# A change to a kernel

A Trainium2 kernel in Tile. Each change is traced through the code before it is run; then its result is given, and at the end why.

## The inputs

From the reference program:

~~~python
D_MODEL = 2048
BATCH = 1
SEQ = 256
DEPTH = 1
PLE_DIM = 256
N_HEADS = 16
HEAD_DIM = 128
D_ATTN = N_HEADS * HEAD_DIM
D_RNN = ((4 * D_MODEL // 3 + 255) // 256) * 256
N_RNN_BLOCKS = 16
RNN_BLOCK = D_RNN // N_RNN_BLOCKS
CONV_WIDTH = 4
LRU_C = 8.0
D_FF = ((8 * D_MODEL + 3 * 256 - 1) // (3 * 256)) * 256
Q_BLOCK = 128
EPS = 1e-6
IN_WIDTHS = (D_RNN, D_RNN, D_ATTN, D_ATTN, D_ATTN, D_MODEL, D_MODEL)
D_IN = sum(IN_WIDTHS)
IN_SPLIT_POINTS = tuple(int(v) for v in np.cumsum(IN_WIDTHS)[:-1])
DEPTH_2 = 2
D_MIX = D_MODEL
A_HEADS = 4
A_HEAD_DIM = 128
A_QK_HALF = A_HEAD_DIM // 2
D_A = A_HEADS * A_HEAD_DIM
B_HEADS = 8
B_HEAD_DIM = 128
D_B = B_HEADS * B_HEAD_DIM
DILATED_PATTERNS = ((128, 1), (512, 4), (2048, 16))
D_C = D_MIX - D_A - D_B
CONV_WIDTH_2 = 31
BLOCK = 128
N_BUCKETS = 32
MAX_DISTANCE = 2048
N_ATTN_HEADS = A_HEADS + B_HEADS
ALPHA = (2 * DEPTH_2) ** 0.25
BETA = (8 * DEPTH_2) ** -0.25
EPS_2 = 1e-5
D_IN_2 = sum(IN_SIZES)
def setup_inputs(seed=0):
    out = dict(first_inputs(seed))
    for name, value in second_inputs(seed + 1).items():
        if name != "x":
            out[name + "_2"] = value
    return out
def setup_inputs(seed=0):
    import zlib
    import numpy as np
    out = dict(_drawn_inputs(seed))
    spreads = {}
    factors = {'g_mix': 5.259,
     'b_rg_a': 8.0,
     'b_rg_x': 8.0,
     'q_gain': 8.0,
     'k_gain': 8.0,
     'g_ffn': 4.262,
     'g_ple': 27.907,
     'diff_lambda_2': 6.755,
     'diff_head_gain_2': 43.367,
     'conv_b_2': 8.0,
     'conv_ln_g_2': 41.856,
     'conv_ln_b_2': 38.124}
    for name, (base, spread) in spreads.items():
        noise = np.random.default_rng([zlib.crc32(name.encode()), seed]).standard_normal(out[name].shape)
        drawn = base * np.exp(spread * noise) if base else spread * noise
        out[name] = __import__('jax').numpy.asarray(drawn.astype(out[name].dtype))
    for name, factor in factors.items():
        out[name] = (out[name] * factor).astype(out[name].dtype)
    return out
~~~

## The kernel

This version passes the check below.

~~~python
import math
from collections import deque
from contextlib import ExitStack, nullcontext
import numpy as np
import concourse.bass as bass
from concourse import mybir
from concourse._compat import with_exitstack
F32 = mybir.dt.float32
F32R = mybir.dt.float32r
AF = mybir.ActivationFunctionType
OP = mybir.AluOpType
AX = mybir.AxisListType
T = 256
D = 2048
KD = D // 128
D_RNN = 2816
KR = D_RNN // 128
RNN_BLOCK = 176
H1 = 16
D_FF = 5632
KF = D_FF // 128
EPS = 1e-6
EPS_2 = 1e-5
LRU_C = 8.0
DEPTH_2 = 2
A_H, B_H = 4, 8
TAPS = 31
ALPHA = (2 * DEPTH_2) ** 0.25
N_BUCKETS = 32
MAX_DISTANCE = 2048
NEG = -1e30
G = 8
LA = 3
WARM = 9
NW = 14
N_CHUNKS = 7852
NT = -(-N_CHUNKS // G)
COL_XR, COL_GR, COL_Q, COL_K, COL_V, COL_GA, COL_GB = 0, 22, 44, 60, 76, 92, 108
C2_AQ, C2_AK, C2_AV, C2_AG = 0, 4, 8, 12
C2_BQ, C2_BK, C2_BV, C2_BG = 16, 24, 32, 40
C2_CU, C2_CGLU, C2_CG = 48, 52, 56
VW = 512
VEC = {}
def _vec_layout():
    at = 0
    for name, n in (
        ("g_mix", KD), ("conv_w", 4 * KR), ("conv_b", KR), ("b_rg_a", KR), ("b_rg_x", KR),
        ("lru_lambda", KR), ("q_gain", 1), ("k_gain", 1), ("g_ffn", KD), ("g_ple", KD),
        ("head_gain0", 1), ("head_gain1", 1), ("dw0", 4 * TAPS), ("dw1", 4 * TAPS),
        ("cb0", 4), ("cb1", 4), ("clg0", 4), ("clg1", 4), ("clb0", 4), ("clb1", 4),
        ("ln0", 2 * KD), ("ln1", 2 * KD), ("lam0", 256), ("lam1", 256),
    ):
        VEC[name] = (at, n)
        at += n
    return at
NV = _vec_layout()
def rg_span(m):
    lo = (m * 128) // RNN_BLOCK * RNN_BLOCK
    hi = min(((m * 128 + 127) // RNN_BLOCK + 1) * RNN_BLOCK, D_RNN)
    return range(lo // 128, (hi - 1) // 128 + 1)
@with_exitstack
def hybrid_kernel(ctx, tc, wst, xin, pin, vec, cst, relb, onehot, out, order):
    nc = tc.nc
    V, S, PE = nc.vector, nc.scalar, nc.tensor
    fix = ctx.enter_context(tc.tile_pool(name="fix", bufs=1))
    pool = ctx.enter_context(tc.tile_pool(name="pool", bufs=1))
    wp = ctx.enter_context(tc.tile_pool(name="wp", bufs=1))
    ps = ctx.enter_context(tc.tile_pool(name="ps", bufs=1, space=bass.MemoryType.PSUM))
    dram = ctx.enter_context(tc.tile_pool(name="dram", bufs=1, space=bass.MemoryType.DRAM))
    ctx.enter_context(tc.manual_schedule(engines={mybir.EngineType.PE}))
    SETS = {AF.Ln: "natural_log_exp_and_others", AF.Exp: "natural_log_exp_and_others",
            AF.Sigmoid: "sigmoid_and_others", AF.Tanh: "sigmoid_and_others",
            AF.Silu: "silu_and_others", AF.Sqrt: "sqrt_and_others",
            AF.Gelu_apprx_tanh: "gelu_apprx_tanh_and_others"}
    epoch = {"set": None, "ins": []}
    after = mybir.DependencyInfo(mybir.DependencyClass.NoSync, mybir.DependencyReason.DATA)
    def act(o, i, func, **kw):
        if func not in SETS:
            return S.activation(o, i, func, **kw)
        if SETS[func] != epoch["set"]:
            p = S.preload_act_table_set(SETS[func]).ins
            for q in epoch["ins"]:
                tc.add_manual_dep(p, q.name, after, reason="table order")
            epoch["set"], epoch["ins"] = SETS[func], [p]
        r = S.activation(o, i, func, **kw)
        tc.add_manual_dep(r.ins, epoch["ins"][0].name, after, reason="table order")
        epoch["ins"].append(r.ins)
        return r
    uid = [0]
    def nm(s):
        uid[0] += 1
        return f"{s}_{uid[0]}"
    def slot(dt=F32, cols=512):
        return pool.tile([128, cols], dt, name=nm("c"), tag="c", bufs=51)
    halves = {}
    def ct(key="t"):
        if key in halves:
            return halves.pop(key)[:, 256:512]
        t = halves[key] = slot()
        return t[:, 0:256]
    def alone(key):
        halves.pop(key, None)
    def hl(w, n=256):
        return w[:, 0:n], w[:, n:2 * n]
    def wt(cols=384, dt=F32):
        return pool.tile([128, cols], dt, name=nm("w"), tag="w", bufs=NW)
    def st(cols=2):
        return pool.tile([128, cols], F32, name=nm("s"), tag="s", bufs=24)
    def pm(cols=256):
        return ps.tile([128, cols], F32, name=nm("pm"), tag="mm", bufs=4)
    def pa(cols=512):
        return ps.tile([128, cols], F32, name=nm("pa"), tag="at", bufs=2)
    def pst(cols=512):
        return ps.tile([128, cols], F32, name=nm("pst"), tag="st", bufs=2)
    x = fix.tile([128, KD, T], F32, name="x")
    sv = fix.tile([128, NV], F32, name="sv")
    cs = fix.tile([128, 640], F32, name="cs")
    gm = fix.tile([128, KD], F32, name="gm")
    ident = cs[:, 0:128]
    negtri = cs[:, 128:256]
    maskneg = cs[:, 256:640]
    onesD = fix.tile([128, 128], F32, name="onesD")
    ones5 = fix.tile([128, 128], F32, name="ones5")
    ones1 = fix.tile([128, 128], F32, name="ones1")
    negones = fix.tile([128, 128], F32, name="negones")
    e6 = fix.tile([128, 1], F32, name="e6")
    e5 = fix.tile([128, 1], F32, name="e5")
    one = fix.tile([128, 1], F32, name="one")
    for t, val in ((onesD, 1.0 / D), (ones5, 1.0 / 512), (ones1, 1.0 / 128), (negones, -1.0),
                   (e6, EPS), (e5, EPS_2), (one, 1.0)):
        V.memset(t, val)
    eps_t = {EPS: e6, EPS_2: e5}
    def vcol(name, j=0):
        at, n = VEC[name]
        assert j < n
        return sv[:, at + j:at + j + 1]
    hi_t, lo_t = {}, {}
    state = {"prep": LA + 1}
    def prep(t, between=lambda: None):
        raw = wp.tile([128, G * 128], F32, name=nm("raw"), tag="raw", bufs=LA + 2)
        mid = 0 if t else G * 64
        if mid:
            nc.sync.dma_start(raw[:, :mid], wst[t, :, :mid])
            nc.sync.dma_start(gm, vec[:, 0:KD])
            nc.sync.dma_start(x[:, 0:2], xin[:, 0:2])
        nc.sync.dma_start(raw[:, mid:], wst[t, :, mid:])
        if 0 < t < KD // 2:
            nc.sync.dma_start(x[:, 2 * t:2 * t + 2], xin[:, 2 * t:2 * t + 2])
        h = wp.tile([128, G * 128], F32R, name=nm("whi"), tag="whi", bufs=LA + 1)
        lo = wp.tile([128, G * 128], F32R, name=nm("wlo"), tag="wlo", bufs=LA + 1)
        n = 2 if t < 2 else 1
        for j in range(n):
            if j:
                between()
            s = slice(j * G * 128 // n, (j + 1) * G * 128 // n)
            with tc.high_priority() if t >= KD // 2 else nullcontext():
                act(h[:, s], raw[:, s], AF.Copy)
                V.tensor_tensor(lo[:, s], raw[:, s], h[:, s].bitcast(F32), op=OP.subtract)
        hi_t[t], lo_t[t] = h, lo
    def wnext(key, kr, mc, n=1):
        i = len(order)
        t, c = divmod(i, G)
        assert c + n <= G
        while state["prep"] <= min(t + LA, NT - 1):
            prep(state["prep"])
            state["prep"] += 1
        for j in range(n):
            order.append((key, kr, mc + j))
        for old in [o for o in hi_t if o < t]:
            del hi_t[old], lo_t[old]
        s = slice(c * 128, (c + n) * 128)
        return hi_t[t][:, s], lo_t[t][:, s]
    def mm3(o, w, a, first, last):
        wh, wl = w
        n = o.shape[-1]
        if n == 512:
            PE.matmul(o, wh, a[:, 0:512], start=first, stop=False)
            PE.matmul(o[:, 256:512], wl, a[:, 0:256], start=False, stop=last)
        else:
            PE.matmul(o, wh, a[:, 0:n], start=first, stop=False)
            PE.matmul(o, wh, a[:, n:2 * n], start=False, stop=False)
            PE.matmul(o, wl, a[:, 0:n], start=False, stop=last)
    def joined(o, key, by=None, t=None, urgent=True):
        t = ct(key) if t is None else t
        with tc.high_priority() if urgent else nullcontext():
            act(t, o[:, 256:512], AF.Copy)
            V.tensor_tensor(t, o[:, 0:256], t, op=OP.add)
            if by is not None:
                V.tensor_tensor(t, t, by, op=OP.mult)
        return t
    def add_to(y, o):
        V.tensor_tensor(y, o[:, 256:512], y, op=OP.add)
        V.tensor_tensor(y, o[:, 0:256], y, op=OP.add)
    sides = deque()
    def nothing():
        pass
    def side(n=1):
        for _ in range(n):
            if sides:
                sides.popleft()()
    def flush():
        while sides:
            sides.popleft()()
    def proj(key, mc, ops, krs=None, cols=512, hooks={}, o=None):
        o = pm(cols) if o is None else o
        krs = list(krs if krs is not None else range(len(ops)))
        for j, (kr, a) in enumerate(zip(krs, ops)):
            if j in hooks:
                hooks[j]()
            mm3(o, wnext(key, kr, mc), a, j == 0, j == len(ops) - 1)
        return o
    def proj4(keys, ops, cols=512, hooks={}):
        os = [pm(cols) if j < 3 else pa(cols) for j in range(len(keys))]
        ws = [wnext(key, 0, mc) for key, mc in keys]
        if cols == 512:
            parts = [(slice(0, 256), 0, 0), (slice(256, 512), 0, 1), (slice(256, 512), 1, 0)]
        else:
            parts = [(slice(0, cols), i, j) for i, j in ((0, 0), (0, 1), (1, 0))]
        n = min(cols, 256) if cols == 512 else cols
        for p, (to, i, j) in enumerate(parts):
            for o, w in zip(os, ws):
                PE.matmul(o[:, to], w[i], ops[0][:, j * n:(j + 1) * n], start=p == 0, stop=False)
        for kr in range(1, KD - 2):
            if kr in hooks:
                hooks[kr]()
            for o, (key, mc) in zip(os, keys):
                mm3(o, wnext(key, kr, mc), ops[kr], False, False)
        for o, (key, mc) in zip(os, keys):
            for kr in range(KD - 2, KD):
                mm3(o, wnext(key, kr, mc), ops[kr], False, kr == KD - 1)
        return os
    def vproj(key, mc, ops, scale_cols, sides_between=True):
        os = [pm(512) for _ in range(2)]
        for kr, a in enumerate(ops):
            ah, al = hl(a)
            wh, wl = wnext(key, kr, mc, 4)
            first, last = kr == 0, kr == len(ops) - 1
            for b, o in enumerate(os):
                tb = slice(b * 128, (b + 1) * 128)
                PE.matmul(o, ah[:, tb], wh, start=first, stop=False)
                PE.matmul(o, ah[:, tb], wl, start=False, stop=False)
                PE.matmul(o, al[:, tb], wh, start=False, stop=last)
            if sides_between and kr % 4 == 3:
                side()
        v = []
        for b, o in enumerate(os):
            t = slot()
            if scale_cols is None:
                act(t, o, AF.Copy)
            else:
                act(t, o, AF.Copy, scale=scale_cols[:, b:b + 1])
            v.append([t[:, j * 128:(j + 1) * 128] for j in range(4)])
        return v
    def split(src):
        w = slot(F32R)
        h, lo = hl(w)
        act(h, src, AF.Copy)
        V.tensor_tensor(lo, src, h.bitcast(F32), op=OP.subtract)
        return w
    def split_g(src, gcol):
        w = slot(F32R)
        h, lo = hl(w)
        act(h, src, AF.Copy, scale=gcol)
        V.scalar_tensor_tensor(lo, src, gcol, h.bitcast(F32), op0=OP.mult, op1=OP.subtract)
        return w
    def rsqrt(ms, eps, y0, s):
        act(y0, ms, AF.Ln, bias=eps_t[eps])
        act(y0, y0, AF.Exp, scale=-0.5)
        epoch["ins"].append(act(s, y0, AF.Square).ins)
        act(y0, y0, AF.Copy, scale=-0.5)
        V.scalar_tensor_tensor(s, ms, eps, s, op0=OP.add, op1=OP.mult)
        V.scalar_tensor_tensor(y0, s, -3.0, y0, op0=OP.add, op1=OP.mult)
        return y0
    def add_sq(acc, src, first, E=V):
        if first:
            return act(acc, src, AF.Square)
        t = ct()
        r = act(t, src, AF.Square)
        E.tensor_tensor(acc, acc, t, op=OP.add)
        return r
    def rms_scale(acc):
        p = pst()
        PE.matmul(p[:, :256], onesD, acc, start=True, stop=True)
        t = slot()
        return rsqrt(p[:, :256], EPS, t[:, 0:256], t[:, 256:512])
    warm = pa()
    for j in range(WARM):
        PE.matmul(warm[:, 0:128], ones5, onesD, start=True, stop=True)
    ops, acc, behind = [], slot(), []
    def first_ops(k):
        w = slot(F32R)
        h, lo = hl(w)
        if k % 2:
            V.tensor_scalar(h, x[:, k], gm[:, k:k + 1], None, op0=OP.mult)
        else:
            with tc.high_priority() if k == 0 else nullcontext():
                act(h, x[:, k], AF.Copy, scale=gm[:, k:k + 1])
        r = V.scalar_tensor_tensor(lo, x[:, k], gm[:, k:k + 1], h.bitcast(F32), op0=OP.mult, op1=OP.subtract)
        ops.append(w)
        behind[:] = [r]
    def squares(k):
        t = acc if k == 0 else slot()
        behind.append(act(t, x[:, k:k + 2].rearrange("p a t -> p (a t)"), AF.Square))
        if k:
            behind.append(V.tensor_tensor(acc, acc, t, op=OP.add))
    def first_two(k):
        first_ops(k)
        first_ops(k + 1)
    for t in range(LA + 1):
        prep(t, lambda: first_two(2 * t))
        if t > 1:
            first_two(2 * t)
    rr = {}
    def late_loads():
        nc.sync.dma_start(sv, vec)
    def more_ops():
        k = len(ops)
        first_two(k)
    def token_scale():
        with tc.high_priority():
            V.tensor_tensor(acc[:, 0:256], acc[:, 0:256], acc[:, 256:512], op=OP.add)
            rr["R"] = rms_scale(acc[:, 0:256])
        pc = pst()
        for b in range(2):
            PE.matmul(pc[:, 2 * b:2 * b + 2], acc[:, b * 128:(b + 1) * 128], onesD[:, 0:2], start=True, stop=True)
        rr["Rc"] = rsqrt(pc[:, 0:4:2], EPS, st(), st())
    first4 = proj4([("w_in", COL_XR), ("w_in", COL_GR), ("w_in", COL_XR + 1), ("w_in", COL_GR + 1)], ops,
                   hooks={3: more_ops, 5: more_ops, 7: more_ops, 9: more_ops, 10: late_loads})
    for j, o in enumerate(first4):
        first4[j] = joined(o, "first")
    for k in range(0, KD, 2):
        squares(k)
    sp = pool.tile([128, KR], F32, name="sp")
    cneg = pool.tile([128, KR], F32, name="cneg")
    cpos = pool.tile([128, KR], F32, name="cpos")
    a0 = VEC["lru_lambda"][0]
    lam = sv[:, a0:a0 + KR]
    stack = ExitStack()
    for r in behind:
        stack.enter_context(tc.issue_after(r.ins))
    qscale = pool.tile([128, 1], F32, name="qscale")
    V.tensor_scalar(qscale, vcol("q_gain"), 1.0 / math.sqrt(128.0), None, op0=OP.mult)
    act(sp, lam, AF.Abs)
    act(sp, sp, AF.Exp, scale=-1.0)
    act(sp, sp, AF.Ln, bias=one)
    V.tensor_scalar(cpos, lam, -1.0, 0.0, op0=OP.mult, op1=OP.max)
    V.tensor_tensor(sp, sp, cpos, op=OP.add)
    V.tensor_scalar(cneg, sp, -LRU_C, None, op0=OP.mult)
    V.tensor_scalar(cpos, sp, LRU_C, None, op0=OP.mult)
    nlams, gcols = [], []
    for layer in range(DEPTH_2):
        lam_init = 0.8 - 0.6 * math.exp(-0.3 * layer)
        nlam, gcol = fix.tile([128, 1], F32, name=f"nlam{layer}"), fix.tile([128, 1], F32, name=f"gcol{layer}")
        lt, ls = ct(), st()
        a0 = VEC[f"lam{layer}"][0]
        lv = sv[:, a0:a0 + 256].rearrange("p (a b d) -> p a b d", a=2, b=2)
        V.tensor_tensor(lt[:, 0:128].rearrange("p (a d) -> p a d", a=2), lv[:, :, 0, :], lv[:, :, 1, :], op=OP.mult)
        V.reduce_sum(ls, lt[:, 0:128].rearrange("p (a d) -> p a d", a=2), axis=AX.X)
        act(ls, ls, AF.Exp)
        V.tensor_tensor(nlam, ls[:, 1:2], ls[:, 0:1], op=OP.subtract)
        V.tensor_scalar(nlam, nlam, -lam_init, None, op0=OP.add)
        V.tensor_scalar(gcol, vcol(f"head_gain{layer}"), 1.0 - lam_init, None, op0=OP.mult)
        nlams.append(nlam)
        gcols.append(gcol)
    stack.close()
    xc, xcs, gr, rt, it, yr = {}, {}, {}, {}, {}, {}
    def xr_job(m):
        o = first4[2 * m] if m < 2 else first5 if m == 2 else proj("w_in", COL_XR + m, ops)
        R = rr["R"]
        pad = wt(259)
        V.memset(pad[:, 0:3], 0.0)
        if m < 2:
            V.tensor_tensor(pad[:, 3:259], o, R, op=OP.mult)
        else:
            joined(o, None, R, pad[:, 3:259])
        c = ct("xc")
        V.tensor_scalar(c, pad[:, 0:256], vcol("conv_w", m), vcol("conv_b", m), op0=OP.mult, op1=OP.add)
        for k in range(1, 4):
            V.scalar_tensor_tensor(c, pad[:, k:k + 256], vcol("conv_w", k * KR + m), c, op0=OP.mult, op1=OP.add)
        xc[m], xcs[m] = c, split(c)
    def gr_job(m):
        o = first4[2 * m + 1] if m < 2 else first6 if m == 2 else proj("w_in", COL_GR + m, ops)
        R = rr["R"]
        if m < 2:
            gr[m] = ct("gr")
            V.tensor_tensor(gr[m], o, R, op=OP.mult)
        else:
            gr[m] = joined(o, "gr", R)
    def rg_job(m):
        span = rg_span(m)
        both = pm(512)
        for j, (key, d) in enumerate((("rg_a", rt), ("rg_x", it))):
            proj(key, m, [xcs[k] for k in span], span, o=both[:, j * 256:(j + 1) * 256])
        t = slot()
        rt[m], it[m] = t[:, 0:256], t[:, 256:512]
        with tc.high_priority():
            act(t, both, AF.Copy)
        for k in [k for k in xcs if all(k not in rg_span(mm) for mm in range(m + 1, KR))]:
            del xcs[k]
    at = {}
    def lru(ms):
        tt = {}
        def sig(ms):
            for m in ms:
                act(rt[m], rt[m], AF.Sigmoid, bias=vcol("b_rg_a", m))
                act(it[m], it[m], AF.Sigmoid, bias=vcol("b_rg_x", m))
        def tanh():
            for m in ms:
                tt[m] = ct("tt")
                act(tt[m], rt[m], AF.Tanh, scale=cpos[:, m:m + 1])
                nc.gpsimd.tensor_tensor(it[m], it[m], xc.pop(m), op=OP.mult)
        def decay():
            for m in ms:
                act(rt[m], rt[m], AF.Exp, scale=cneg[:, m:m + 1])
                s = ct()
                act(s, rt[m], AF.Square)
                V.scalar_tensor_tensor(tt[m], s, 1.0, tt[m], op0=OP.add, op1=OP.mult)
        def gelu():
            for m in ms:
                act(gr[m], gr[m], AF.Gelu_apprx_tanh)
        def root():
            for m in ms:
                act(tt[m], tt[m], AF.Sqrt)
                nc.gpsimd.tensor_tensor(it[m], it[m], tt[m], op=OP.mult)
        def scan(ms):
            for m in ms:
                V.tensor_tensor_scan(tt[m], rt[m], it[m], initial=0.0, op0=OP.mult, op1=OP.add)
                V.tensor_tensor(gr[m], gr[m], tt[m], op=OP.mult)
                yr[m] = split(gr[m])
                del gr[m], rt[m], it[m], tt[m]
        h = (len(ms) + 1) // 2
        sides.extend([lambda: sig(ms[:h]), lambda: sig(ms[h:]), tanh, decay, gelu, root,
                      lambda: scan(ms[:h]), lambda: scan(ms[h:])])
    gates = {}
    def gate_job(m, col):
        o = proj("w_in", col + m, ops)
        gates[m] = joined(o, "gates", rr["R"])
    ready, batch = 0, []
    first5 = proj("w_in", COL_XR + 2, ops)
    first6 = proj("w_in", COL_GR + 2, ops, hooks={10: token_scale})
    for m in range(KR):
        xr_job(m)
        side()
        gr_job(m)
        side()
        if m == KR - 1:
            gate_job(0, COL_GA)
            side()
        while ready < KR and rg_span(ready)[-1] <= m - min(2 if m < 4 else 1, KR - 1 - m):
            rg_job(ready)
            side()
            batch.append(ready)
            ready += 1
            if len(batch) == 4 or ready == KR:
                lru(tuple(batch))
                batch = []
    assert ready == KR
    R, Rc = rr["R"], rr["Rc"]
    for m in range(1, KD):
        gate_job(m, COL_GA)
        side()
    flush()
    for m in range(KD):
        act(gates[m], gates[m], AF.Sigmoid)
    yrl = [yr.pop(m) for m in range(KR)]
    for m in range(KD):
        V.tensor_tensor(gates[m], joined(proj("w_rnn_out", m, yrl), "t"), gates[m], op=OP.mult)
    mixr = dict(gates)
    gates.clear()
    del yrl
    nc.sync.dma_start(cs, cst[:, :640])
    ones1r = fix.tile([128, 128], F32R, name="ones1r")
    negonesr = fix.tile([128, 128], F32R, name="negonesr")
    negtrir = fix.tile([128, 128], F32R, name="negtrir")
    for r, f in ((ones1r, ones1), (negonesr, negones), (negtrir, negtri)):
        act(r, f, AF.Copy)
    def pool_split(s, h, lo):
        act(h, s, AF.Copy)
        nc.gpsimd.tensor_tensor(lo, s, h.bitcast(F32), op=OP.subtract)
        return h, lo
    def sum2(o, w, a, first=True, last=True):
        PE.matmul(o, w, a[0], start=first, stop=False)
        PE.matmul(o, w, a[1], start=False, stop=last)
    def head_job(col, gcol):
        o = proj("w_in", col, ops)
        q = joined(o, "qk", R)
        s = ct()
        with tc.high_priority():
            act(s, q, AF.Square)
            s = pool_split(s, *hl(slot(F32R)))
        def fin():
            p = pst()
            sum2(p[:, :256], ones1r, s)
            r = rsqrt(p[:, :256], EPS, ct(), ct())
            V.scalar_tensor_tensor(q, q, gcol, r, op0=OP.mult, op1=OP.mult)
        return q, fin
    yo = {}
    def stick_stages(h, q, k, v0, v1):
        d = {}
        def s1():
            p = pa()
            PE.matmul(p[:, 0:256], k[:, 0:128], q, start=True, stop=True)
            PE.matmul(p[:, 256:384], k[:, 128:256], q[:, 128:256], start=True, stop=True)
            z, t = wt(), wt()
            V.tensor_tensor(z, p[:, :384], maskneg, op=OP.add)
            act(t, z, AF.Abs)
            act(t, t, AF.Exp, scale=-1.0)
            act(t, t, AF.Ln, bias=one)
            V.scalar_tensor_tensor(t, z, 0.0, t, op0=OP.max, op1=OP.add)
            d["z"], d["t"] = z, pool_split(t, wt(384, F32R), wt(384, F32R))
        def s2():
            p = pa()
            t, z = d["t"], d["z"]
            sum2(p[:, 0:384], negtrir, t, last=False)
            sum2(p[:, 128:256], negonesr, [a[:, 256:384] for a in t], first=False)
            V.tensor_tensor(z, p[:, :384], z, op=OP.add)
            act(z, z, AF.Exp)
        def s3():
            p = pa()
            w = d["z"]
            PE.matmul(p[:, 0:256], v0, w[:, 0:256], start=True, stop=False)
            PE.matmul(p[:, 128:256], v1, w[:, 256:384], start=False, stop=True)
            yo[h] = split(p[:, 0:256])
            d.clear()
        return s1, s2, s3
    def interleave(stages, urgent=False):
        n = len(stages)
        k = len(stages[0])
        def step(i):
            for j in range(k - 1, -1, -1):
                if 0 <= i - 2 * j < n:
                    with tc.high_priority() if urgent else nullcontext():
                        stages[i - 2 * j][j]()
        return [lambda i=i: step(i) for i in range(n + 2 * (k - 1))]
    for g in range(4):
        qs, ks = [], []
        late = []
        for lst, col, gc in ((qs, COL_Q, qscale), (ks, COL_K, vcol("k_gain"))):
            for j in range(4):
                q, fin = head_job(col + 4 * g + j, gc)
                lst.append(q)
                side()
                late.append(fin)
                if len(late) > 2:
                    late.pop(0)()
        v = vproj("w_in", COL_V + 4 * g, ops, Rc)
        for fin in late:
            fin()
        flush()
        sides.extend(interleave([stick_stages(4 * g + j, qs[j], ks[j], v[0][j], v[1][j]) for j in range(4)]))
    del qs, ks, v, q, fin
    for m in range(KD):
        gate_job(m, COL_GB)
        side()
    flush()
    for m in range(KD):
        act(gates[m], gates[m], AF.Sigmoid)
    del ops
    yol = [yo.pop(h) for h in range(H1)]
    mix = []
    for m in range(KD):
        V.tensor_tensor(gates[m], joined(proj("w_attn_out", m, yol), "t"), gates[m], op=OP.mult)
        V.tensor_tensor(gates[m], gates[m], mixr[m], op=OP.add)
        mix.append(split(gates[m]))
    gates.clear()
    mixr.clear()
    del yol
    ops = []
    acc = ct("acc")
    for m in range(KD):
        o = proj("w_o", m, mix)
        add_to(x[:, m], o)
        ops.append(split_g(x[:, m], vcol("g_ffn", m)))
        add_sq(acc, x[:, m], m == 0)
    del mix
    R = None
    bias = []
    rows = dram.tile([A_H + B_H, 384], F32, name="rows")
    scratch = dram.tile([A_H + B_H, 128, 384], F32, name="scratch")
    rel_sb = pool.tile([128, A_H + B_H], F32, name="rel_sb")
    oh = wt()
    nc.gpsimd.memset(rel_sb, 0.0)
    nc.gpsimd.memset(oh, 0.0)
    nc.gpsimd.dma_start(rel_sb[:N_BUCKETS], relb)
    nc.gpsimd.dma_start(oh[:N_BUCKETS], onehot)
    lc = wt()
    nc.gpsimd.dma_start(lc[:A_H + B_H], cst[:A_H + B_H, 640:1024])
    def bias_build():
        p = pa()
        PE.matmul(p[:A_H + B_H, :384], rel_sb, oh, start=True, stop=True)
        V.tensor_tensor(lc[:A_H + B_H], p[:A_H + B_H, :384], lc[:A_H + B_H], op=OP.add)
        nc.gpsimd.dma_start(rows, lc[:A_H + B_H])
        nc.gpsimd.dma_start(scratch, bass.AP(tensor=rows.tensor, offset=rows.offset,
                                             ap=[[384, A_H + B_H], [0, 128], [1, 384]]))
    def bias_load(h):
        bias.append(ct("bias"))
        nc.gpsimd.dma_start(bias[h], bass.AP(tensor=scratch.tensor, offset=scratch.offset + h * 128 * 384 + 127,
                                             ap=[[383, 128], [1, 256]]))
    sides.append(bias_build)
    half = KF // 2
    for hf in range(2):
        hid = []
        for f in range(half):
            m = hf * half + f
            og = proj("w_ffn_gu", m, ops)
            ou = proj("w_ffn_gu", KF + m, ops) if R is None else None
            R = R if ou is None else rms_scale(acc)
            s = joined(og, "t", R, urgent=False)
            act(s, s, AF.Silu)
            side()
            ou = ou or proj("w_ffn_gu", KF + m, ops)
            u = joined(ou, "t", urgent=False)
            V.tensor_tensor(s, u, s, op=OP.mult)
            hid.append(split(s))
        if hf:
            ops2, acc = [], ct("acc")
            del ops
            psplit = []
            for k in range(2):
                t = ct()
                nc.gpsimd.dma_start(t, pin[:, k])
                psplit.append(split(t))
        for m in range(KD):
            o = proj("w_ffn_down", m, hid, range(hf * half, (hf + 1) * half))
            t = joined(o, "t", R, urgent=False)
            V.tensor_tensor(x[:, m], x[:, m], t, op=OP.add)
            if hf:
                ops2.append(split_g(x[:, m], vcol("g_ple", m)))
                add_sq(acc, x[:, m], m == 0)
        del hid
    flush()
    ops = ops2
    del ops2
    pp = []
    for m in range(KD):
        if m % 2 == 0:
            both = pm(512)
        proj("w_ple_proj", m, psplit, o=both[:, m % 2 * 256:m % 2 * 256 + 256])
        if m % 2:
            t = slot()
            pp += [t[:, 0:256], t[:, 256:512]]
            with tc.high_priority():
                if m % 4 == 1:
                    V.tensor_copy(t, both)
                else:
                    act(t, both, AF.Copy)
    R = rms_scale(acc)
    nops = []
    for m in range(KD):
        o = proj("w_ple_gate", m, ops)
        with tc.high_priority() if m > KD - 4 else nullcontext():
            t = joined(o, "t", R, urgent=False)
            act(t, t, AF.Sigmoid)
            V.tensor_tensor(t, t, pp[m], op=OP.mult)
            V.tensor_tensor(x[:, m], x[:, m], t, op=OP.add)
            nops.append(split(x[:, m]))
        if m < A_H + B_H:
            bias_load(m)
    ops = nops
    del nops, pp, psplit
    def softmax(p, h, scale):
        s = wt()
        b = bias[h]
        V.scalar_tensor_tensor(s[:, 0:256], p[:, 0:256], scale, b, op0=OP.mult, op1=OP.add)
        V.scalar_tensor_tensor(s[:, 256:384], p[:, 256:384], scale, b[:, 128:256], op0=OP.mult, op1=OP.add)
        mx, l = st(), st()
        V.reduce_max(mx[:, 0:1], s[:, 0:256], axis=AX.X)
        V.reduce_max(mx[:, 1:2], s[:, 256:384], axis=AX.X)
        V.tensor_scalar(mx, mx, -1.0, None, op0=OP.mult)
        act(s[:, 0:256], s[:, 0:256], AF.Exp, bias=mx[:, 0:1], accum_out=l[:, 0:1])
        act(s[:, 256:384], s[:, 256:384], AF.Exp, bias=mx[:, 1:2], accum_out=l[:, 1:2])
        V.reciprocal(l, l)
        return s, l
    def scale_rows(s, l):
        V.tensor_scalar(s[:, 0:256], s[:, 0:256], l[:, 0:1], None, op0=OP.mult)
        V.tensor_scalar(s[:, 256:384], s[:, 256:384], l[:, 1:2], None, op0=OP.mult)
    def scores(q, k):
        p = pa()
        PE.matmul(p[:, 0:256], q[:, 128:256], k, start=True, stop=True)
        PE.matmul(p[:, 256:384], q[:, 0:128], k[:, 0:128], start=True, stop=True)
        return p
    def apart(t):
        w = slot()
        a, b = hl(w)
        nc.gpsimd.memset(a[64:128], 0.0)
        nc.gpsimd.memset(b[0:64], 0.0)
        act(a[0:64], t[0:64], AF.Copy)
        act(b[64:128], t[64:128], AF.Copy)
        return w
    def transposed(s):
        p = pa()
        PE.transpose(p[:, 0:128], s[:, 256:384], ident)
        PE.transpose(p[:, 128:256], s[:, 0:128], ident)
        PE.transpose(p[:, 256:384], s[:, 128:256], ident)
        w = wt()
        act(w, p[:, :384], AF.Copy)
        return w
    def weighted(w, v0, v1):
        p = pa()
        PE.matmul(p[:, 0:256], v0, w[:, 0:256], start=True, stop=False)
        PE.matmul(p[:, 128:256], v1, w[:, 256:384], start=False, stop=True)
        return p[:, 0:256]
    def dil_stages(h, q, k, v0, v1, res):
        d = {}
        def s1():
            d["s"], l = softmax(scores(q, k), A_H + h, 128.0 ** -0.5)
            scale_rows(d["s"], l)
        def s2():
            d["w"] = transposed(d.pop("s"))
        def s3():
            o = weighted(d.pop("w"), v0, v1)
            t = ct("resb")
            V.tensor_copy(t, o)
            res[h] = t
        return s1, s2, s3
    def diff_stages(h, q, k, v0, v1, nlam, gcol, res):
        d = {}
        def s1():
            d["a"], l = softmax(scores(q[:, 0:256], k), h, 64.0 ** -0.5)
            scale_rows(d["a"], l)
        def s1b():
            s, l = softmax(scores(q[:, 256:512], k), h, 64.0 ** -0.5)
            a = d["a"]
            V.tensor_tensor(l, l, nlam.to_broadcast([128, 2]), op=OP.mult)
            V.scalar_tensor_tensor(a[:, 0:256], s[:, 0:256], l[:, 0:1], a[:, 0:256], op0=OP.mult, op1=OP.add)
            V.scalar_tensor_tensor(a[:, 256:384], s[:, 256:384], l[:, 1:2], a[:, 256:384], op0=OP.mult, op1=OP.add)
        def s2():
            d["w"] = transposed(d.pop("a"))
        def s3():
            o = weighted(d.pop("w"), v0, v1)
            t, s = ct("resa"), ct()
            act(t, o, AF.Copy)
            act(s, o, AF.Square)
            d["t"], d["s"] = t, pool_split(s, *hl(slot(F32R)))
        def s4():
            t = d.pop("t")
            p = pst()
            sum2(p[:, :256], ones1r, d.pop("s"))
            r = rsqrt(p[:, :256], EPS_2, ct(), ct())
            V.scalar_tensor_tensor(t, t, gcol, r, op0=OP.mult, op1=OP.mult)
            res[h] = t
        return s1, s1b, s2, s3, s4
    for layer in range(DEPTH_2):
        W = f"w_in_2_{layer}"
        lam_init = 0.8 - 0.6 * math.exp(-0.3 * layer)
        nlam, gcol = nlams[layer], gcols[layer]
        hp, cacc = [], []
        dq = deque()
        def folded(o, key):
            wgb = st()
            t = ct(key)
            with tc.high_priority():
                V.tensor_copy(wgb, o[:, 256:258])
                V.tensor_scalar(wgb[:, 0:1], wgb[:, 0:1], -1.0, None, op0=OP.mult)
                V.scalar_tensor_tensor(t, ln["mean"], wgb[:, 0:1], o[:, 0:256], op0=OP.mult, op1=OP.add)
            V.tensor_tensor(t, t, ln["r"], op=OP.mult)
            return t, wgb[:, 1:2]
        def glu(c, u, g):
            s = ct()
            act(s, g[0], AF.Sigmoid, **({} if g[1] is None else {"bias": g[1]}))
            pad = wt(286)
            V.memset(pad[:, 0:30], 0.0)
            if u[1] is None:
                V.tensor_tensor(pad[:, 30:286], u[0], s, op=OP.mult)
            else:
                V.scalar_tensor_tensor(pad[:, 30:286], u[0], u[1], s, op0=OP.add, op1=OP.mult)
            hp.append(pad)
            a = ct("cacc")
            cacc.append(a)
            def tap(k):
                wcol = vcol(f"dw{layer}", 4 * k + c)
                if k == 0:
                    V.tensor_scalar(a, pad[:, 0:256], wcol, vcol(f"cb{layer}", c), op0=OP.mult, op1=OP.add)
                else:
                    V.scalar_tensor_tensor(a, pad[:, k:k + 256], wcol, a, op0=OP.mult, op1=OP.add)
            for k in range(TAPS):
                dq.append(lambda k=k: tap(k))
        def bg(n):
            for _ in range(n):
                if dq:
                    dq.popleft()()
        if layer:
            o4 = proj4([(W, C2_CU), (W, C2_CGLU), (W, C2_CU + 1), (W, C2_CGLU + 1)], dgs, 258, {2: stats})
            o4 = [folded(o, "fold") for o in o4]
            ops = []
            for c in range(4):
                if c > 1:
                    o4 += [folded(proj(W, col + c, dgs, cols=258), "fold") for col in (C2_CU, C2_CGLU)]
                glu(c, o4[2 * c], o4[2 * c + 1])
                for m in range(4 * c, 4 * c + 4):
                    normed(m)
                    ops.append(split(x[:, m]))
            del o4
        else:
            o4 = proj4([(W, C2_CU), (W, C2_CGLU), (W, C2_CU + 1), (W, C2_CGLU + 1)], ops)
            o4 = [joined(o, "t") for o in o4]
            for c in range(4):
                if c > 1:
                    o4 += [joined(proj(W, col + c, ops), "t") for col in (C2_CU, C2_CGLU)]
                glu(c, (o4[2 * c], None), (o4[2 * c + 1], None))
            del o4
        def plain(col, key):
            return joined(proj(W, col, ops), key)
        aq, ak = [], []
        for lst, col in ((aq, C2_AQ), (ak, C2_AK)):
            for j in range(A_H):
                if layer and lst is aq:
                    t, b = folded(proj(W, col + j, dgs, cols=258), "aqk")
                    act(t, t, AF.Identity, bias=b)
                else:
                    t = plain(col + j, "aqk")
                lst.append(apart(t) if lst is aq else t)
                bg(4)
        if layer:
            del dgs
        av = vproj(W, C2_AV, ops, None)
        bg(16)
        res_a, res_b = {}, {}
        sides.extend(interleave([diff_stages(h, aq[h], ak[h], av[0][h], av[1][h], nlam, gcol, res_a) for h in range(A_H)], True))
        del aq, ak, av
        cn = {}
        def conv_sum():
            s = ct()
            V.tensor_tensor(s, cacc[0], cacc[1], op=OP.add)
            V.tensor_tensor(s, s, cacc[2], op=OP.add)
            V.tensor_tensor(s, s, cacc[3], op=OP.add)
            cn["s"] = s
        def conv_center():
            p = pst()
            PE.matmul(p[:, :256], ones5, cn.pop("s"), start=True, stop=True)
            for c in range(4):
                V.tensor_tensor(cacc[c], cacc[c], p[:, :256], op=OP.subtract)
            q = ct()
            for c in range(4):
                add_sq(q, cacc[c], c == 0)
            cn["q"] = q
        def conv_norm():
            p = pst()
            PE.matmul(p[:, :256], ones5, cn.pop("q"), start=True, stop=True)
            r = rsqrt(p[:, :256], EPS_2, ct(), ct())
            for c in range(4):
                V.tensor_tensor(cacc[c], cacc[c], r, op=OP.mult)
        for g in range(2):
            bq, bk = [], []
            for lst, col in ((bq, C2_BQ), (bk, C2_BK)):
                for j in range(4):
                    lst.append(plain(col + 4 * g + j, "bqk"))
                    bg(5 if g == 0 else 4)
                    side()
            bv = vproj(W, C2_BV + 4 * g, ops, None)
            bg(16)
            assert not sides
            seq = interleave([dil_stages(4 * g + j, bq[j], bk[j], bv[0][j], bv[1][j], res_b) for j in range(4)], True)
            if g == 1:
                assert not dq
                hp.clear()
                conv_sum()
                seq.insert(3, conv_center)
                seq.insert(6, conv_norm)
            sides.extend(seq)
            del bq, bk, bv
        pre = {}
        for c in range(4):
            for name, col in (("cg", C2_CG), ("ag", C2_AG), ("bg", C2_BG)):
                pre[name, c] = plain(col + c, f"pre{name}")
                side()
        assert not sides
        flush()
        yops, sc = [], []
        def gated(key, kr, value):
            t = pre.pop(key)
            act(t, t, AF.Silu)
            V.tensor_tensor(t, value, t, op=OP.mult)
            yops.append((kr, split(t)))
        for h in range(4, B_H):
            t = joined(proj(W, C2_BG + h, ops), "t", urgent=False)
            if h == 4:
                for c in range(4):
                    act(cacc[c], cacc[c], AF.Silu, bias=vcol(f"clb{layer}", c), scale=vcol(f"clg{layer}", c))
                    sc.append(split(cacc[c]))
                late = []
            act(t, t, AF.Silu)
            V.tensor_tensor(t, res_b.pop(h), t, op=OP.mult)
            late.append((4 + h, split(t)))
            gated(("ag", h - 4), h - 4, res_a.pop(h - 4))
            gated(("bg", h - 4), h, res_b.pop(h - 4))
        yops += late
        for c in range(4):
            gated(("cg", c), 12 + c, proj(f"conv_pw_2_{layer}", c, sc, cols=256))
        del sc, late, t
        cacc.clear()
        del ops
        last = layer == DEPTH_2 - 1
        lnat = VEC[f"ln{layer}"][0]
        accd, accq = ct("sums"), ct("sums")
        shift = ct("shift")
        alone("shift")
        krs = [kr for kr, _ in yops]
        yo2 = [a for _, a in yops]
        dgs = []
        def centred(m):
            if m == 0:
                V.tensor_copy(accd, x[:, 0])
                act(accq, x[:, 0], AF.Square)
            elif m < KD - 1:
                V.tensor_tensor(accd, accd, x[:, m], op=OP.add)
                add_sq(accq, x[:, m], False)
            if not last:
                w = slot(F32R, 516)
                h, lo = hl(w, 258)
                gb = sv[:, lnat + 2 * m:lnat + 2 * m + 2]
                act(h[:, 0:256], x[:, m], AF.Copy, scale=gb[:, 0:1])
                V.tensor_copy(h[:, 256:258], gb)
                V.scalar_tensor_tensor(lo[:, 0:256], x[:, m], gb[:, 0:1], h[:, 0:256].bitcast(F32),
                                       op0=OP.mult, op1=OP.subtract)
                V.tensor_tensor(lo[:, 256:258], gb, h[:, 256:258].bitcast(F32), op=OP.subtract)
                dgs.append(w)
        for m in range(KD):
            o = proj(f"w_out_2_{layer}", m, yo2, krs)
            if m == 0:
                V.scalar_tensor_tensor(x[:, 0], x[:, 0], ALPHA, o[:, 256:512], op0=OP.mult, op1=OP.add)
                V.tensor_tensor(x[:, 0], x[:, 0], o[:, 0:256], op=OP.add)
                continue
            if m == 1:
                p = pst()
                PE.matmul(p[:, :256], ones1, x[:, 0], start=True, stop=True)
                act(shift, p[:, :256], AF.Copy)
                V.tensor_tensor(x[:, 0], x[:, 0], shift, op=OP.subtract)
                centred(0)
                for j in range(1, KD):
                    V.scalar_tensor_tensor(x[:, j], x[:, j], ALPHA, shift, op0=OP.mult, op1=OP.subtract)
            add_to(x[:, m], o)
            centred(m)
        sq = ct()
        act(sq, x[:, KD - 1], AF.Square)
        del yops, yo2
        ln = {}
        def stats():
            pd, pq = pst(), pst()
            PE.matmul(pd[:, 0:256], onesD, accd, start=True, stop=False)
            PE.matmul(pq[:, 0:256], onesD, accq, start=True, stop=False)
            PE.matmul(pd[:, 0:256], onesD, x[:, KD - 1], start=False, stop=True)
            PE.matmul(pq[:, 0:256], onesD, sq, start=False, stop=True)
            var, mean = ct(), ct("ln")
            act(var, pd[:, 0:256], AF.Square)
            act(mean, pd[:, 0:256], AF.Copy)
            V.tensor_tensor(var, pq[:, 0:256], var, op=OP.subtract)
            ln["mean"], ln["r"] = mean, rsqrt(var, EPS_2, ct("ln"), ct())
        def affine(m, E=S):
            g, b = (sv[:, lnat + 2 * m + j:lnat + 2 * m + j + 1] for j in range(2))
            if E is S:
                act(x[:, m], x[:, m], AF.Identity, bias=b, scale=g)
            else:
                E.tensor_scalar(x[:, m], x[:, m], g, b, op0=OP.mult, op1=OP.add)
        def normed(m):
            E = nc.gpsimd if m % 2 else V
            E.tensor_tensor(x[:, m], x[:, m], ln["mean"], op=OP.subtract)
            V.tensor_tensor(x[:, m], x[:, m], ln["r"], op=OP.mult)
            affine(m)
        if last:
            P = nc.gpsimd
            ghalf = st(KD)
            V.tensor_scalar(ghalf, sv[:, lnat:lnat + 2 * KD:2], -0.5, None, op0=OP.mult)
            def over(E, lo, hi, by, op):
                b = by.unsqueeze(1).to_broadcast([128, hi - lo, T]) if hi - lo > 1 else by
                o = x[:, lo:hi] if hi - lo > 1 else x[:, lo]
                return E.tensor_tensor(o, o, b, op=op)
            pd, pq, pr = pst(), pst(), pa()
            with tc.high_priority():
                PE.matmul(pd[:, 0:256], onesD, accd, start=True, stop=False)
                PE.matmul(pq[:, 0:256], onesD, accq, start=True, stop=False)
                PE.matmul(pd[:, 0:256], onesD, x[:, KD - 1], start=False, stop=True)
                PE.matmul(pq[:, 0:256], onesD, sq, start=False, stop=True)
                mean_p, r_p = pd[:, 0:256], pr[:, 0:256]
                var, y0, s = ct(), ct(), ct()
                mean, r = hl(slot())
                act(var, mean_p, AF.Square)
                act(mean, mean_p, AF.Copy)
                V.tensor_tensor(var, pq[:, 0:256], var, op=OP.subtract)
                act(y0, var, AF.Ln, bias=eps_t[EPS_2])
                act(y0, y0, AF.Exp, scale=-0.5)
                act(s, y0, AF.Square)
            gap = [over(V, lo, lo + 2, mean_p, OP.subtract) for lo in (0, 2)]
            with tc.high_priority():
                with ExitStack() as st_:
                    for g_ in gap:
                        st_.enter_context(tc.issue_after(g_.ins))
                    V.scalar_tensor_tensor(s, var, EPS_2, s, op0=OP.add, op1=OP.mult)
                    done = V.scalar_tensor_tensor(r_p, s, -3.0, y0, op0=OP.add, op1=OP.mult)
                act(r, r_p, AF.Copy)
            over(P, 14, 15, mean, OP.subtract)
            over(P, 15, 16, mean, OP.subtract)
            over(P, 13, 14, mean, OP.subtract)
            def affine_by(E, m):
                g, b = ghalf[:, m:m + 1], sv[:, lnat + 2 * m + 1:lnat + 2 * m + 2]
                if E is S:
                    act(x[:, m], x[:, m], AF.Identity, bias=b, scale=g)
                else:
                    E.tensor_scalar(x[:, m], x[:, m], g, b, op0=OP.mult, op1=OP.add)
            with tc.issue_after(done.ins):
                for lo in (0, 2):
                    over(V, lo, lo + 2, r_p, OP.mult)
                for lo in (4, 6, 8, 10):
                    over(V, lo, lo + 2, mean_p, OP.subtract)
                    over(V, lo, lo + 2, r_p, OP.mult)
                over(V, 12, 13, mean_p, OP.subtract)
                over(V, 12, 13, r_p, OP.mult)
                for m in (14, 15, 13):
                    over(P, m, m + 1, r, OP.mult)
                for m in (0, 1, 2, 3, 14, 4, 5, 6, 15, 7, 8, 9):
                    affine_by(S, m)
                for m in (10, 11, 12, 13):
                    affine_by(V, m)
            for lo in (0, 2, 4, 6, 14, 8, 10, 12):
                nc.sync.dma_start(out[:, lo:lo + 2], x[:, lo:lo + 2])
def _bucket(d):
    d = np.maximum(d, 0)
    exact = N_BUCKETS // 2
    df = np.maximum(d, 1).astype(np.float64)
    large = exact + (np.log(df / exact) / math.log(MAX_DISTANCE / exact) * (N_BUCKETS - exact)).astype(np.int64)
    return np.where(d < exact, d, np.minimum(large, N_BUCKETS - 1))
def _constants():
    c = np.zeros((128, 1024), np.float32)
    i = np.arange(128)
    c[:, 0:128] = np.eye(128)
    c[:, 128:256] = -(i[:, None] >= i[None, :]).astype(np.float32)
    m = np.where(i[:, None] < i[None, :], 0.0, NEG)
    c[:, 256:384] = m
    c[:, 512:640] = m
    t = 255 - np.arange(384)
    c[:A_H, 640:1024] = np.where(t >= 0, 0.0, NEG)
    n = (t <= 128).astype(int) + (t % 4 == 0) + (t % 16 == 0)
    c[A_H:A_H + B_H, 640:1024] = np.where((t >= 0) & (n > 0), np.log(np.maximum(n, 1)), NEG)
    oh = ((_bucket(t)[None, :] == np.arange(N_BUCKETS)[:, None]) & (t >= 0)[None, :]).astype(np.float32)
    return c, oh
def _pack_vectors(a):
    v = np.zeros((128, NV), np.float32)
    def put(name, z):
        at, n = VEC[name]
        v[:, at:at + n] = np.asarray(z).reshape(n, 128).T
    for name in ("g_mix", "conv_w", "conv_b", "b_rg_a", "b_rg_x", "lru_lambda", "q_gain", "k_gain", "g_ffn", "g_ple"):
        put(name, a[name][0])
    for i in range(DEPTH_2):
        put(f"head_gain{i}", a["diff_head_gain_2"][i])
        put(f"dw{i}", a["conv_dw_2"][i])
        put(f"cb{i}", a["conv_b_2"][i])
        put(f"clg{i}", a["conv_ln_g_2"][i])
        put(f"clb{i}", a["conv_ln_b_2"][i])
        put(f"ln{i}", np.stack([a["ln_g_2"][i].reshape(KD, 128), a["ln_b_2"][i].reshape(KD, 128)], 1))
        at, n = VEC[f"lam{i}"]
        v[:, at:at + n] = np.asarray(a["diff_lambda_2"][i]).reshape(1, n)
    return v
def _pack_weights(a, order):
    mats = {n: a[n][0] for n in ("w_in", "w_rnn_out", "w_attn_out", "w_o", "w_ffn_gu", "w_ffn_down",
                                 "w_ple_gate", "w_ple_proj")}
    for i in range(DEPTH_2):
        mats[f"w_in_2_{i}"] = a["w_in_2"][i]
        mats[f"conv_pw_2_{i}"] = a["conv_pw_2"][i]
        mats[f"w_out_2_{i}"] = a["w_out_2"][i]
    for key, name in (("rg_a", "w_rg_a"), ("rg_x", "w_rg_x")):
        full = np.zeros((D_RNN, D_RNN), np.float32)
        for b in range(D_RNN // RNN_BLOCK):
            s = slice(b * RNN_BLOCK, (b + 1) * RNN_BLOCK)
            full[s, s] = a[name][0, b]
        mats[key] = full
    w = np.zeros((NT, 128, G, 128), np.float32)
    for i, (key, kr, mc) in enumerate(order):
        w[i // G, :, i % G] = mats[key][kr * 128:(kr + 1) * 128, mc * 128:(mc + 1) * 128]
    return w.reshape(NT, 128, G * 128)
def kernel(**inputs):
    import concourse.bacc as _bacc
    import concourse.tile as _tile
    from concourse.bass_utils import run_bass_kernel_spmd as _run
    a = {k: np.asarray(v) for k, v in inputs.items()}
    nc = _bacc.Bacc("TRN2", target_bir_lowering=False, num_devices=1)
    def ein(name, shape):
        return nc.dram_tensor(name, shape, F32, kind="ExternalInput").ap()
    shapes = {"wst": (NT, 128, G * 128), "xin": (128, KD, T), "pin": (128, 2, T), "vec": (128, NV),
              "cst": (128, 1024), "relb": (N_BUCKETS, A_H + B_H), "onehot": (N_BUCKETS, 384)}
    aps = {n: ein(n + "_dram", s) for n, s in shapes.items()}
    out = nc.dram_tensor("out_dram", (128, KD, T), F32, kind="ExternalOutput").ap()
    order = []
    with _tile.TileContext(nc) as tc:
        hybrid_kernel(tc, *[aps[n] for n in shapes], out, order)
    assert len(order) == N_CHUNKS, len(order)
    cst, onehot = _constants()
    arrays = {
        "wst": _pack_weights(a, order),
        "xin": np.ascontiguousarray(a["x"][0].T.reshape(KD, 128, T).transpose(1, 0, 2)),
        "pin": np.ascontiguousarray(a["p"][0, 0].T.reshape(2, 128, T).transpose(1, 0, 2)),
        "vec": _pack_vectors(a),
        "cst": cst,
        "relb": np.ascontiguousarray(a["rel_bias_2"]),
        "onehot": onehot,
    }
    r = _run(nc, [{n + "_dram": arrays[n] for n in shapes}], core_ids=[0])
    got = r.results[0]["out_dram"]
    return np.ascontiguousarray(got.transpose(1, 0, 2).reshape(D, T).T).reshape(1, T, D)
~~~

## The check

Each version is built for the chip and then run in the instruction-level simulator with its race detector on. The run must end, and the outputs must be finite and agree with the reference within bounds. A version can fail by a data race, a semaphore race, a deadlock, NaN or inf, wrong values, a read of memory that it has not written, or a refusal by the build. The simulator fills memory that was never written with NaN and refuses most reads of bytes that still belong to an earlier tile. Tile gives a tile its slot at its first write; tiles of one tag take their slots in the order in which the code first writes them, while other ready work may be reordered; a deadlock over slots is found when the kernel is built.

## Change 1, to the kernel above

~~~diff
--- before.py
+++ after.py
@@ -116,6 +116,7 @@
     sv = fix.tile([128, NV], F32, name="sv")
     cs = fix.tile([128, 640], F32, name="cs")
     gm = fix.tile([128, KD], F32, name="gm")
+    nc.sync.dma_start(gm, vec[:, 0:KD])
     ident = cs[:, 0:128]
     negtri = cs[:, 128:256]
     maskneg = cs[:, 256:640]
@@ -138,13 +139,13 @@
     state = {"prep": LA + 1}
     def prep(t, between=lambda: None):
         raw = wp.tile([128, G * 128], F32, name=nm("raw"), tag="raw", bufs=LA + 2)
-        mid = 0 if t else G * 64
+        mid = G * 64 if t < 2 else 0
         if mid:
             nc.sync.dma_start(raw[:, :mid], wst[t, :, :mid])
-            nc.sync.dma_start(gm, vec[:, 0:KD])
-            nc.sync.dma_start(x[:, 0:2], xin[:, 0:2])
+            for k in range(2 * t, 2 * t + 2):
+                nc.sync.dma_start(x[:, k], xin[:, k])
         nc.sync.dma_start(raw[:, mid:], wst[t, :, mid:])
-        if 0 < t < KD // 2:
+        if not mid and t < KD // 2:
             nc.sync.dma_start(x[:, 2 * t:2 * t + 2], xin[:, 2 * t:2 * t + 2])
         h = wp.tile([128, G * 128], F32R, name=nm("whi"), tag="whi", bufs=LA + 1)
         lo = wp.tile([128, G * 128], F32R, name=nm("wlo"), tag="wlo", bufs=LA + 1)
@@ -328,8 +329,6 @@
                    hooks={3: more_ops, 5: more_ops, 7: more_ops, 9: more_ops, 10: late_loads})
     for j, o in enumerate(first4):
         first4[j] = joined(o, "first")
-    for k in range(0, KD, 2):
-        squares(k)
     sp = pool.tile([128, KR], F32, name="sp")
     cneg = pool.tile([128, KR], F32, name="cneg")
     cpos = pool.tile([128, KR], F32, name="cpos")
@@ -365,7 +364,7 @@
     stack.close()
     xc, xcs, gr, rt, it, yr = {}, {}, {}, {}, {}, {}
     def xr_job(m):
-        o = first4[2 * m] if m < 2 else first5 if m == 2 else proj("w_in", COL_XR + m, ops)
+        o = first4[2 * m] if m < 2 else first5 if m == 2 else first7 if m == 3 else proj("w_in", COL_XR + m, ops)
         R = rr["R"]
         pad = wt(259)
         V.memset(pad[:, 0:3], 0.0)
@@ -437,7 +436,8 @@
         gates[m] = joined(o, "gates", rr["R"])
     ready, batch = 0, []
     first5 = proj("w_in", COL_XR + 2, ops)
-    first6 = proj("w_in", COL_GR + 2, ops, hooks={10: token_scale})
+    first6 = proj("w_in", COL_GR + 2, ops)
+    first7 = proj("w_in", COL_XR + 3, ops, hooks={10: token_scale})
     for m in range(KR):
         xr_job(m)
         side()
@@ -446,7 +446,7 @@
         if m == KR - 1:
             gate_job(0, COL_GA)
             side()
-        while ready < KR and rg_span(ready)[-1] <= m - min(2 if m < 4 else 1, KR - 1 - m):
+        while ready < KR and rg_span(ready)[-1] <= m - min(3 if m < 6 else 1, KR - 1 - m):
             rg_job(ready)
             side()
             batch.append(ready)
~~~

### Trace

Step 1. The hunks in order.
- Hunk 1 adds `nc.sync.dma_start(gm, vec[:, 0:KD])` directly after the `gm` tile.
- Hunk 2 makes `mid = G * 64 if t < 2 else 0`, splitting the raw load for t = 0 and t = 1. It moves the gm load out and loads `x[:, k]` one by one for k in 2t..2t+1. The later x load is guarded by `not mid and t < KD // 2`.
- Hunk 3 deletes the loop `for k in range(0, KD, 2): squares(k)`. It touches `acc` (tag "c") and the list `behind`.
- Hunk 4 makes `xr_job(3)` use `first7`.
- Hunk 5 adds `first7 = proj("w_in", COL_XR + 3, ops, hooks={10: token_scale})` and takes the hook away from `first6`. PSUM tag "mm" is touched.
- Hunk 6 changes the lag from 2 for m < 4 to 3 for m < 6.

Step 2. Hunk 1: is gm written before its first reader? The first reader is `first_ops(0)`, reached through `between` in `prep(0)`. The new DMA is traced before that and covers all 16 columns. `VEC["g_mix"]` is (0, KD), so `vec[:, 0:KD]` is the right source. Tile orders the read after the DMA. The old write in `prep(0)` is gone, so there is exactly one writer.

Step 3. Hunk 2: is every x block loaded once, and every raw byte?
- t = 0: mid = 512; raw[:, :512], x[:,0], x[:,1], then raw[:, 512:1024].
- t = 1: mid = 512; the same halves, with x[:,2] and x[:,3].
- t = 2: mid = 0, `raw[:, 0:]` is the whole tile; x[:, 4:6].
- t = 7: x[:, 14:16].
- t = 8: 8 < 8 is false, so no x load.

Blocks 0..15 are each loaded once. For shape, `x[:, k]` is [128, 256], and `xin[:, k]` is [128, 256] with a contiguous last dimension. In prep(0), `between` runs at j = 1, after the x loads in trace order; prep(1) does the same and reads x[:,2] and x[:,3]. This hunk closes on those counts.

Step 4. Hunk 3: who writes `acc` now? The tile is made in `ops, acc, behind = [], slot(), []`. `slot()` only calls `pool.tile`, which writes nothing. The only code that filled it was `squares`:
`t = acc if k == 0 else slot()` followed by `behind.append(act(t, x[:, k:k + 2]..., AF.Square))`, and for k > 0 `V.tensor_tensor(acc, acc, t, op=OP.add)`.
The question is whether a call to `squares` was moved elsewhere instead of dropped. The hunk headers allow a check. Hunk 2 goes from 138 to 139 with 13 lines on each side, so the offset stays +1. Hunk 3 starts at 328 against 329, still +1, so nothing is inserted between, where `first_two`, `more_ops`, `late_loads` and `token_scale` stand. Hunk 3 drops two lines, giving offset -1. Hunk 4 is 365 against 364 with equal counts. Hunk 5 is 437 against 436 and adds one line, giving 0. Hunk 6 is 446 against 446. No other line was added. In the full text `more_ops` does only `k = len(ops)` and `first_two(k)`; `first_ops` writes `w` and `behind`, never `acc`. `squares` is left defined and is never called.

Step 5. Who reads `acc` first? `token_scale`, at hook 10 of `first7`:
`V.tensor_tensor(acc[:, 0:256], acc[:, 0:256], acc[:, 256:512], op=OP.add)`.
Both inputs are columns of `acc` that no instruction has written. The instruction also writes `acc[:, 0:256]`, which is the tile's first write and therefore where it gets a slot, but its operands are read first. Columns 256:512 are never written by anything. The next readers are `rms_scale(acc[:, 0:256])`, through `PE.matmul(p[:, :256], onesD, acc...)`, and the `pc` matmuls. The later rebinding `acc = ct("acc")` comes only after the `w_o` section.

What do the bytes hold? If the slot is fresh, they were never written and hold NaN. If the slot was used by an earlier tile of tag "c", such as a `joined` half, they belong to that earlier tile. Either case is a read of data the tile never wrote. Without a refusal of that read, R would be NaN or meaningless, and every output passes through R. The read comes before any of that.

Step 6. Does the deletion break `behind`? `first_ops` ends with `behind[:] = [r]`, so after the last hook it holds the lo split of k = 15. `for r in behind: stack.enter_context(tc.issue_after(r.ins))` has one entry and is sound. More_ops at hooks 3, 5, 7 and 9 takes ops from 8 to 16. `ops` has 16 entries before `first5`.

Step 7. Hunks 4 and 5: indices and PSUM. `first4` gives up three "mm" banks and one "at" bank after the `joined`-style adds. `first5`, `first6` and `first7` hold three of four "mm" slots. `token_scale` uses `pst`, tag "st" with two buffers: one in `rms_scale`, one for `pc`. `xr_job(0)`, `gr_job(0)`, `xr_job(1)` and `gr_job(1)` take no "mm" tile. At m = 2 `first5` and `first6` are read and freed; at m = 3 `first7` is read. `gr_job(3)` calls proj with a free fourth slot. `rr["R"]` is set at hook 10, before `xr_job(0)`. No slot cycle appears. The chunk total is unchanged, since xr of 3 is only projected earlier, and `order` follows trace order, so the packed weights match.

Step 8. Hunk 6: the lag. `rg_span(0)` is 0..1, since hi = 176. The first `rg_job` needs 1 <= m - 3, so m = 4, when xcs 0..4 exist. For m >= 6 the lag is 1. At m = 21, min(1, 0) = 0 and the last span ends at 21, so `assert ready == KR` holds. xcs entries are deleted only when no later span uses them, so no key is missing. The few extra live slots are small against 51.

Step 9. Weighing. The loads, chunk order, PSUM use and lag hold. The one fault is certain on every schedule: `token_scale` adds two halves of an `acc` tile that no remaining instruction fills. It is met as soon as that Vector add runs, ahead of any NaN or wrong output, which would only be its consequences. A refusal of the unwritten tile while building is possible but rests on no printed line. The forecast is a read of memory that was never written or still belongs to an earlier tile.

Verdict before the run: it reads memory that it has not written, or goes out of bounds (chance of passing: 2 in 100).

### Result

The version read memory that it had not written, or went out of bounds.

~~~text
RuntimeError: Attempt to read data for sbuf tensor c_2_100 (id: 17) accessed memory that's uninitialized
~~~

## Trying a fix

Steps 4 and 5 found this. `warm = pa()` takes name number 1, so `c_2` is `acc`; 100 and id 17 are likely internal suffixes. The deleted `squares` loop was its only source. Restoring it after the `first4` joins supplies both halves before `token_scale`.

~~~diff
--- before.py
+++ after.py
@@ -330,4 +330,6 @@
     for j, o in enumerate(first4):
         first4[j] = joined(o, "first")
+    for k in range(0, KD, 2):
+        squares(k)
     sp = pool.tile([128, KR], F32, name="sp")
     cneg = pool.tile([128, KR], F32, name="cneg")
~~~

Eight calls cover x blocks 0 to 15 and fill all 512 columns of `acc` before `token_scale` in `first7`. The seven temporary slots existed in the passing kernel. `first5`, `first6` and `first7` hold three of four "mm" slots, leaving one for `gr_job(3)`. The longer lag ends at m = 6, before the many `yr` tiles exist, so 51 slots should suffice. A slot cycle made by the restored calls is the remaining, small risk. Chance of passing: 93 in 100.

The patched version passed the check.

The pass confirms that refilling `acc` cures the fault, and no slot cycle showed; the patched version was not run on a chip. It adds no order beyond what the kernel had. It takes back hunk 3, while the split loads, `first7` and the longer lag stay. No run tested those hunks one by one, so none is proven alone. The calls could also stand elsewhere, as long as `squares(0)` comes first and each is traced after its x loads and before `token_scale`; no other place was tried.

## Why change 1 failed

The deciding rule, that unwritten bytes may as a rule not be read, comes from the stated check and the message. A slot() call requests a tile and stores nothing. The passing kernel was protected by the deleted loop, which is traced before the hooked projection.

A chip would be harmed too (not run). By the code, `rms_scale` and `rr["Rc"]` would be computed from leftover SBUF bytes, and R multiplies the projections, so the values would be wrong.

The trace in hindsight. The cause was reached. Steps 4 and 5 decided it.

Step 5 has one false statement: "The later rebinding `acc = ct("acc")` comes only after the `w_o` section". It stands before the `proj("w_o", m, mix)` loop, whose `add_sq` fills the new tile. The cause does not depend on it.

The result settles step 5's alternative of never-written or earlier-owned bytes: the message says uninitialized. It also settles step 9's doubt about a build refusal, since the error is raised on a read of data. The hunks closed in steps 2, 3, 7 and 8 are also in the patched version, which passed with them. No step rested on left-out lines.

To carry over. When a change deletes calls that write a tile, search the whole code for another call of that helper or another writer, and check that every byte the first reader takes is still written before that read.
